# A change to a kernel

A Trainium2 kernel in raw Bass. Each change is traced through the code before it is run; then its result is given, and at the end why.

## The inputs

From the reference program:

~~~python
D_MODEL = 1024
BATCH = 1
SEQ = 512
DEPTH = 1
RWKV_HEAD_DIM = 64
RWKV_HEADS = D_MODEL // (2 * RWKV_HEAD_DIM)
RWKV_WIDTH = RWKV_HEADS * RWKV_HEAD_DIM
DECAY_LORA = 64
ICLR_LORA = 64
GATE_LORA = 128
GN_EPS = 64e-5
N_DIR = 2
DA_HEAD_DIM = 64
DA_HEADS = D_MODEL // (4 * DA_HEAD_DIM)
DA_V_DIM = 2 * DA_HEAD_DIM
DA_QK_WIDTH = DA_HEADS * 2 * DA_HEAD_DIM
DA_V_WIDTH = DA_HEADS * DA_V_DIM
SUBLN_EPS = 1e-5
Q_BLOCK = 128
ROPE_THETA = 500000.0
ROPE_DIM = DA_HEAD_DIM // 4
D_FF = 4 * D_MODEL
PLE_DIM = 256
N_BRANCH = 2
RMS_EPS = 1e-6
RWKV_COLS = 3 * RWKV_WIDTH + N_DIR * DECAY_LORA + N_DIR * ICLR_LORA + GATE_LORA
DA_COLS = 2 * DA_QK_WIDTH + DA_V_WIDTH
GATE_COLS = N_BRANCH * D_MODEL
IN_COLS = RWKV_COLS + DA_COLS + GATE_COLS
CTX_LEN = 256
GRID_W = 64
RET_HEADS = 4
RET_DK = 128
RET_DV = 128
RET_CHUNK = 128
RET_W = RET_HEADS * RET_DV
RET_SCALE = RET_DK ** -0.5
ATT_HEADS = 8
ATT_KV_HEADS = 2
ATT_GROUP = ATT_HEADS // ATT_KV_HEADS
ATT_HD = 64
EPS = 1e-6
def setup_inputs(seed=0):
    out = dict(first_inputs(seed))
    for name, value in second_inputs(seed + 1).items():
        if name != "x":
            out[name + "_2"] = value
    return out
def setup_inputs(seed=0):
    import zlib
    import numpy as np
    out = dict(_drawn_inputs(seed))
    spreads = {}
    factors = {'rwkv_w2': 8.0,
     'rwkv_a2': 7.043,
     'rwkv_k_k': 4.258,
     'rwkv_k_a': 3.56,
     'rwkv_ln_w': 4.355,
     'rwkv_ln_b': 8.0,
     'da_lk1': 5.232,
     'da_lq2': 5.833,
     'da_lk2': 8.0,
     'da_subln_w': 2.758,
     'norm_ple': 8.0,
     'c_ctx_2': 3.975,
     'norm1_g_2': 8.0,
     'norm2_g_2': 22.745,
     'ret_gn_g_2': 8.0,
     'q_norm_g_2': 8.0,
     'k_norm_g_2': 8.0,
     'final_norm_g_2': 7.596}
    for name, (base, spread) in spreads.items():
        noise = np.random.default_rng([zlib.crc32(name.encode()), seed]).standard_normal(out[name].shape)
        drawn = base * np.exp(spread * noise) if base else spread * noise
        out[name] = jnp.asarray(drawn.astype(out[name].dtype))
    for name, factor in factors.items():
        out[name] = (out[name] * factor).astype(out[name].dtype)
    return out
~~~

## The kernel

This version passes the check below. Parts that the changes do not touch are left out, as marked.

~~~python
from contextlib import ExitStack
import numpy as np
import concourse.bass as bass
from concourse import mybir
F32 = mybir.dt.float32
F32R = mybir.dt.float32r
ALU = mybir.AluOpType
ACT = mybir.ActivationFunctionType
AX_X = mybir.AxisListType.X
P = 128
D = 1024
T = 512
TC = 256
KT = D // P
# ... lines 15 to 17 left out
CH = 64
NCH = T // CH
R_TILES = 15
DA_HEADS = 4
FF_GROUPS = 4
# ... lines 23 to 31 left out
KEYS = TC + T
# ... lines 33 to 67 left out
    before = [lambda row, col: row < col, lambda row, col: row > col]
    parts = [before[d](i[:, None] % 64, t64).astype(f) for d in range(2)]
# ... lines 70 to 121 left out
RAW_SLOTS = 4
SPLIT_SLOTS = 3
AHEAD = 2
UNITS_AHEAD = 5
MOD_PARTS = 6
# ... lines 127 to 129 left out
class Job:
    def __init__(self, weight, moving, width=T, unit=None, bank=None):
        self.weight, self.moving, self.width, self.unit, self.bank = weight, moving, width, unit, bank
        self.key = weight if unit is None else (weight, unit)
        self.kt = TILES[weight][2] if unit is None else len(moving)
class Program:
    def __init__(self, nc, ctx, dram):
        self.nc, self.ctx, self.dram = nc, ctx, dram
        self.pair = [ctx.enter_context(nc.psum_tensor(f"pair{i}", [P, 1024], F32)) for i in range(4)]
        self.bank = [self.pair[i // 2][:, 512 * (i % 2):512 * (i % 2) + 512] for i in range(8)]
# ... lines 140 to 144 left out
        self.job_done = self.sem("job_done")
# ... lines 146 to 149 left out
        self.taken = 0
        self.jobs = 0
# ... lines 152 to 158 left out
    def sem(self, name):
        return self.ctx.enter_context(self.nc.semaphore(name))
# ... lines 161 to 165 left out
    def stage_sems_kept(self, prefix, names):
        return {k: self.sem(prefix + k) for k in names}
# ... lines 168 to 174 stand in the diff
                size *= n
            here = at[0]
            at[0] += -(-size // 32) * 32
# ... lines 178 to 183 left out
        for job in jobs:
# ... lines 185 to 199 left out
    def slot_free(self, key):
        n = 1 if key in self.units else 2
        before = [self.half_at[key] + i - 2 * SPLIT_SLOTS for i in range(n)]
        return max([self.last_job[self.half_user[h]] for h in before if h >= 0], default=0)
    def slot(self, key):
        at = self.half_at[key] % (2 * SPLIT_SLOTS)
# ... lines 206 to 229 left out
class Stage:
    jobs = ()
# ... lines 232 to 235 left out
    def before(self, pe, n):
        pass
# ... lines 238 to 243 left out
    def act(self, act, n, bank, done):
        pass
    def dve(self, dve, n, bank, done):
        pass
    def pool(self, pool):
        pass
    def late(self, n):
# ... lines 251 to 253 left out
def gemm_block(pr, hi, lo, stages, first_ahead=(), pe_after=nothing, act_after=nothing, dve_after=nothing, sp_after=nothing,
               sp_between=nothing, between=0, behind=nothing, split_before=0, first_bank=0, sp_first=nothing, pe_first=nothing, pool_first=nothing, act_first=nothing, dve_first=nothing):
    nc = pr.nc
    order = [(stage, n) for stage in stages for n in range(len(stage.jobs))]
    pr.plan([stage.jobs[n] for stage, n in order])
    first, first_split, splits, end = pr.first_job, pr.first_split, len(pr.seq) - pr.first_split, pr.taken
    behind()
    batches, at = [], 0
# ... lines 262 to 367 left out
        self.pr, self.Q, self.out_hi, self.out_lo = pr, Q, out_hi, out_lo
# ... lines 369 to 372 left out
        self.probT, self.oT, self.small, self.lam = (
            scratch("da_" + k, shape) for k, shape in (("probT", [P, TB, T]), ("oT", [P, 4, T]), ("small", [P, 2, 8]), ("lam", [P, 8])))
# ... lines 375 to 403 left out
        pr, nc, s, Q = self.pr, self.pr.nc, self.s, self.Q
# ... lines 405 to 455 left out
        pr, nc, s = self.pr, self.pr.nc, self.s
# ... lines 457 to 499 left out
        pr, nc, s, Q, small = self.pr, self.pr.nc, self.s, self.Q, self.small
# ... lines 501 to 527 left out
        pr, nc, s = self.pr, self.pr.nc, self.s
# ... lines 529 to 553 left out
    def __init__(self, pr, jobs, Q, beside, norm, x_in, consts_in, rstd, start_loads):
        self.pr, self.jobs, self.Q, self.beside, self.norm, self.x_in, self.consts_in, self.rstd = (
            pr, jobs, Q, beside, norm, x_in, consts_in, rstd)
        self.start_loads = start_loads
# ... lines 558 to 608 left out
class Shift(Stage):
    def __init__(self, pr, jobs, U, pad, beside, spill, rstd, gates, activations):
        self.pr, self.jobs, self.U, self.pad, self.beside, self.spill, self.rstd = pr, jobs, U, pad, beside, spill, rstd
        self.gates, self.activations = gates, activations
        self.scaled, self.own, self.added, self.zeroed = (pr.opening("shift_" + k) for k in ("scaled", "own", "added", "zeroed"))
# ... lines 614 to 618 left out
        pr, nc = self.pr, self.pr.nc
# ... lines 620 to 628 left out
    def add(self, dve, n):
        pr, nc, pad, t = self.pr, self.pr.nc, self.pad, RWKV_ORDER[n]
        U = self.U(t)
# ... lines 632 to 656 left out
    def __init__(self, pr, x, x_hi=None, x_lo=None, gain=None):
        self.pr, self.x, self.gain, self.x_hi, self.x_lo = pr, x, gain, x_hi, x_lo
        self.use, self.split = pr.sum_uses, pr.sum_splits
        pr.sum_uses += 1
        pr.sum_splits += gain is not None
    def act(self, act, k):
        if self.gain is not None:
            self.act_hi(act, k)
        self.act_square(act, k)
# ... lines 666 to 668 left out
        pr, nc, u = self.pr, self.pr.nc, self.use
# ... lines 670 to 674 left out
    def dve(self, dve, k):
        if self.gain is not None:
            dve.wait_ge(self.pr.sum_hi, KT * self.split + k + 1)
            self.pr.nc.vector.scalar_tensor_tensor(self.x_lo[:, k, :], self.x[:, k, :], self.gain(k),
                                                   self.x_hi[:, k, :].bitcast(F32), ALU.mult, ALU.subtract)\
                .then_inc(self.pr.sum_lo, 1)
    def dve_add(self, dve, k):
        pr = self.pr
# ... lines 683 to 685 left out
        one = pr.sum_sq[:, 0, :] if k == 1 else pr.sum_acc[:, :]
        pr.nc.vector.tensor_tensor(pr.sum_acc[:, :], one, pr.sum_sq[:, k % 2, :], ALU.add).then_inc(pr.sum_added, 1)
    def pool(self, pool):
        pr, nc, u = self.pr, self.pr.nc, self.use
# ... lines 690 to 701 left out
        pr, nc, u = self.pr, self.pr.nc, self.use
# ... lines 703 to 707 left out
        pr, nc, u = self.pr, self.pr.nc, self.use
# ... lines 709 to 711 left out
        pr, nc, u = self.pr, self.pr.nc, self.use
        act.wait_ge(pr.sum_done, u + 1)
        nc.scalar.activation(rstd, pr.bank[7], ACT.Ln, scale=1.0 / D, bias=pr.eps(0)).then_inc(pr.sum_log, 1)
    def finish_exp(self, act, rstd):
        pr, nc, u = self.pr, self.pr.nc, self.use
        act.wait_ge(pr.sum_log, u + 1)
        nc.scalar.activation(rstd, rstd, ACT.Exp, scale=-0.5).then_inc(pr.sum_rstd, 1)
# ... lines 719 to 728 left out
        self.pr, self.x, self.rstd, self.out_gain, self.first = pr, x, rstd, out_gain, first
# ... lines 730 to 743 left out
        pr, nc = self.pr, self.pr.nc
        k, half = self.steps[i]
# ... lines 746 to 757 left out
        pr, nc, cols = self.pr, self.pr.nc, self.cols(half)
# ... lines 759 to 763 left out
        pr, nc = self.pr, self.pr.nc
# ... lines 765 to 773 left out
        pr, nc, cols = self.pr, self.pr.nc, self.cols(half)
# ... lines 775 to 779 left out
    def dve(self, dve, i):
        for k in self.SCALES.get(self.steps[i], ()):
            self.scale(dve, k, 0)
# ... lines 783 to 788 left out
    def __init__(self, pr, x, hi, lo, gain, shift):
        super().__init__(pr, x, hi, lo, gain)
        self.shift = shift
        self.shift_hi, self.shift_lo = pr.sem("shift_hi"), pr.sem("shift_lo")
# ... lines 793 to 795 left out
        pr, nc, u = self.pr, self.pr.nc, self.use
# ... lines 797 to 799 left out
        x, hi, _ = self.parts(k)
        nc.scalar.activation(hi, x, ACT.Copy, scale=self.gain(k)).then_inc(pr.sum_hi, 1)
# ... lines 802 to 806 left out
        pr, nc = self.pr, self.pr.nc
# ... lines 808 to 813 left out
        x, hi, lo = self.parts(k)
        nc.vector.scalar_tensor_tensor(lo, x, self.gain(k), hi.bitcast(F32), ALU.mult, ALU.subtract).then_inc(pr.sum_lo, 1)
class SplitBefore:
    def __init__(self, pr, hi, lo):
        self.pr, self.w, self.s = pr, pr.taken, len(pr.seq)
        cols, slot = slice(0, TILES[self.w][2] * P), pr.halves // 2 % SPLIT_SLOTS
        self.raw, self.hi, self.lo = pr.raw[:, self.w % RAW_SLOTS, cols], hi[:, slot, cols], lo[:, slot, cols]
    def high(self, act):
        act.wait_ge(*self.pr.landed(self.w))
        self.pr.nc.scalar.copy(self.hi, self.raw).then_inc(self.pr.hi_made, 1)
    def low(self, dve):
        dve.wait_ge(self.pr.hi_made, self.s + 1)
        self.pr.nc.vector.tensor_tensor(self.lo, self.raw, self.hi.bitcast(F32), ALU.subtract).then_inc(self.pr.lo_made, 1)
# ... lines 827 to 835 left out
        self.pr, self.first, self.parts, self.rstd, self.w_hi, self.staged, self.spill = pr, first, parts, rstd, w_hi, staged, spill
        self.hi_made, self.lo_made, self.out, self.stored = (pr.sem("gate_" + k) for k in ("hi", "lo", "out", "stored"))
        self.back = [pr.sem(f"gate_back{i}") for i in range(2)]
        self.tiles, self.point_of, taken = [], {}, 0
# ... lines 840 to 848 left out
        at, pair = self.point_of[j] + 3, self.point_of[j] + 3 - self.start_of_pairs
# ... lines 850 to 861 left out
        pr, nc = self.pr, self.pr.nc
        for at in self.tiles[point]:
# ... lines 864 to 876 left out
    def high(self, act, j):
        pr = self.pr
        act.wait_ge(*pr.landed(self.first + j))
        if j >= 2:
            act.wait_ge(pr.job_done, pr.last_job[self.first + j - 2])
        pr.nc.scalar.copy(self.w_hi[:, j % 2, :], self.weight(j)).then_inc(self.hi_made, 1)
    def low(self, dve, j):
        dve.wait_ge(self.hi_made, j + 1)
        self.pr.nc.vector.tensor_tensor(self.weight_low(j), self.weight(j), self.w_hi[:, j % 2, :].bitcast(F32), ALU.subtract).then_inc(self.lo_made, 1)
    def act(self, act, point):
        pr = self.pr
        for j in range(self.JOBS):
            if self.point_of[j] + 2 == point and j + 2 < self.JOBS:
                self.high(act, j + 2)
    def dve(self, dve, point):
        pr = self.pr
# ... lines 893 to 911 left out
def rwkv_block(pr, U, w_lora, room, spare, gates, back, room_free, earlier, first_weight):
    nc, c = pr.nc, pr.c
    with ExitStack() as ctx:
# ... lines 915 to 941 left out
        TURNED = ((0, "Kt"), (0, "Bh"), (0, "Kh"), (1, "Bh"), (1, "Kh"), (1, "Kt"))
# ... lines 943 to 965 left out
        ORDER = [list(range(NCH)), list(range(NCH))[::-1]]
# ... lines 967 to 1590 left out
        self.pr, self.A, self.B, self.out_hi, self.out_lo = pr, A, B, out_hi, out_lo
# ... lines 1592 to 1596 left out
        self.small, self.qgain = room("at_small", [P, 4, 4]), spare[1]("at_qgain", [P, 1])
# ... lines 1598 to 1606 left out
        self.turned_at, self.added_at = {2: (3,), 4: (4,)}, {1: (2,), 3: (3,), 6: (4,)}
# ... lines 1608 to 1634 left out
        pr, nc, c, s = self.pr, self.pr.nc, self.pr.c, self.s
# ... lines 1636 to 1650 left out
        pr, nc, s = self.pr, self.pr.nc, self.s
# ... lines 1652 to 1663 left out
    def dve(self, dve, h, point):
        pr, nc, s = self.pr, self.pr.nc, self.s
        if (h, point) == (0, 1):
            nc.vector.tensor_scalar(self.qgain[:, :], pr.param("q_norm")(0), ATT_SCALE, None, ALU.mult).then_inc(s["qgain"], 1)
        self.dve_turned(dve, self.turned_in.get((h, point), ()))
        self.dve_added(dve, self.added_in.get((h, point), ()))
    def dve_normed(self, dve, items):
        pr, nc, s = self.pr, self.pr.nc, self.s
# ... lines 1672 to 1694 left out
        pr, nc, s = self.pr, self.pr.nc, self.s
# ... lines 1696 to 1705 left out
        pr, nc, c, s = self.pr, self.pr.nc, self.pr.c, self.s
# ... lines 1707 to 1743 left out
        pr, nc, c, s = self.pr, self.pr.nc, self.pr.c, self.s
# ... lines 1745 to 1779 left out
        pr, nc, c, s = self.pr, self.pr.nc, self.pr.c, self.s
# ... lines 1781 to 1826 left out
        self.pr, self.V = pr, V
# ... lines 1828 to 1867 left out
        for half in range(2):
# ... lines 1869 to 1918 left out
        S = t("scores", [P, 2, TB, T])
        state = t("state", [P, 2, P])
        rstd = decays.turned
# ... lines 1922 to 2085 left out
                    nc.vector.tensor_tensor(out_lo[:, j, :], o[:, j % 2, :], out_hi[:, j, :].bitcast(F32), ALU.subtract).then_inc(s["lo"], 1)
# ... lines 2087 to 2139 left out
    def __init__(self, pr, U, u_gate, g2, rstd, y_hi, y_lo):
        self.pr, self.U, self.u_gate, self.g2, self.rstd, self.y_hi, self.y_lo = pr, U, u_gate, g2, rstd, y_hi, y_lo
        self.first_out, self.summed, self.normed = (pr.passing("ro_" + k) for k in ("first_out", "summed", "normed"))
        (self.landed, self.sg, self.sq, self.var, self.log, self.rstd_made, self.g, self.y, self.hi, self.lo) = (
            pr.passing("ro_" + k) for k in ("in", "sg", "sq", "var", "log", "rstd", "g", "y", "hi", "lo"))
# ... lines 2145 to 2148 left out
        pr, nc, U = self.pr, self.pr.nc, self.U
# ... lines 2150 to 2168 left out
        pr, nc, U = self.pr, self.pr.nc, self.U
# ... lines 2170 to 2189 left out
        pr, nc, U = self.pr, self.pr.nc, self.U
# ... lines 2191 to 2209 left out
    def __init__(self, pr, jobs, G, gates, o_back, beside, load):
        self.pr, self.jobs, self.G, self.gates, self.o_back, self.beside, self.load = pr, jobs, G, gates, o_back, beside, load
        self.sigmoid, self.scaled = pr.passing("merge_sig"), pr.passing("merge_da")
    def before(self, pe, n):
        self.beside.pe(pe, n)
        if n == 0:
            pe.wait_ge(self.o_back, 32)
        if n == 2:
            pe.wait_ge(self.beside.first_out, 1)
        if n == 3:
            pe.wait_ge(self.beside.summed, 1)
# ... lines 2221 to 2231 left out
    def dve(self, dve, n, bank, done):
        self.beside.dve(dve, n)
        dve.wait_ge(self.pr.job_done, done)
        dve.wait_ge(self.sigmoid, n + 1)
        self.pr.nc.vector.tensor_tensor(self.G[:, 8 + n, :], bank, self.G[:, 8 + n, :], ALU.mult).then_inc(self.scaled, 1)
# ... lines 2237 to 2244 left out
    def __init__(self, pr, jobs, G, da, m_hi, m_lo):
        self.pr, self.jobs, self.G, self.da, self.m_hi, self.m_lo = pr, jobs, G, da, m_hi, m_lo
        self.scaled, self.summed, self.hi, self.lo = (pr.passing("merge_" + k) for k in ("rwkv", "sum", "hi", "lo"))
# ... lines 2248 to 2252 left out
    def act(self, act, n, bank, done):
        if n == 0:
            act.wait_ge(self.da.gates.back[0], 16)
            for tile in range(8):
                self.pr.nc.scalar.activation(self.G[:, tile, :], self.G[:, tile, :], ACT.Sigmoid).then_inc(self.da.sigmoid, 1)
        act.wait_ge(self.summed, n + 1)
        self.pr.nc.scalar.copy(self.m_hi[:, n, :], self.G[:, 8 + n, :]).then_inc(self.hi, 1)
    def low(self, dve, n):
        dve.wait_ge(self.hi, n + 1)
        self.pr.nc.vector.tensor_tensor(self.m_lo[:, n, :], self.G[:, 8 + n, :], self.m_hi[:, n, :].bitcast(F32), ALU.subtract)\
            .then_inc(self.lo, 1)
# ... lines 2264 to 2279 left out
    def __init__(self, pr, name, x, moving, norm, gate=None, x_in=None, ready_sem=None):
        self.pr, self.x, self.norm, self.gate, self.x_in, self.ready_sem = pr, x, norm, gate, x_in, ready_sem
        self.jobs = [Job(pr.taken + n, moving) for n in range(KT)]
        self.added = pr.sem(name + "_out")
# ... lines 2284 to 2288 left out
    def act(self, act, n, bank, done):
        if n == KT - 1:
            self.pr.nc.scalar.preload_act_table(ACT.Ln)
        act.wait_ge(self.added, n + 1)
        self.norm.act(act, n)
# ... lines 2294 to 2307 left out
    def __init__(self, *args, last_step, parts_ready, **kwargs):
        super().__init__(*args, **kwargs)
        self.last_step, self.parts_ready = last_step, parts_ready
# ... lines 2311 to 2321 left out
class Modulation:
    def __init__(self, pr, cc, spread, room):
# ... lines 2324 to 2367 left out
    def reduce(self, pe, combo):
# ... lines 2369 to 2371 left out
        at = MOD_PARTS * KT * row + KT * part
# ... lines 2373 to 2377 left out
    def finish(self, dve):
# ... lines 2379 to 2389 left out
        nc.vector.tensor_tensor(pr.gains[:, 3, :], pr.gains[:, 0, :], pr.param_cols("norm_final"), ALU.mult).then_inc(self.made, 1)
# ... lines 2391 to 2393 left out
        nc.vector.tensor_scalar_add(pr.gains[:, 4, :], pr.gains[:, 4, :], RMS_EPS).then_inc(self.made, 1)
# ... lines 2395 to 2410 stand in the diff
    def bank(self, name):
        col = TC * int(name[1])
        return self.pr.bank[4 + "wxyz".index(name[0])][:, col:col + TC]
    def job(self, w, Q, i):
        pr = self.pr
        source, moving, bank = self.UNITS[i]
        if i == 0:
            self.pairs.append(w)
        first, second = pr.raw[:, w % RAW_SLOTS, :], pr.raw[:, (w + 1) % RAW_SLOTS, :]
        raw = {"a11": (first[:, 0:512], pr.landed(w)), "a12": (first[:, 512:1024], pr.landed(w)), "a22": (second[:, 512:1024], pr.landed(w + 1)),
               "s1": (self.sums[0], (self.summed, 4 * Q + 1)), "s2": (self.sums[1], (self.summed, 4 * Q + 2)),
# ... lines 2422 to 2434 stand in the diff
        if Q == 0 and self.UNITS[i][1] in self.turned_ready:
# ... lines 2436 to 2449 stand in the diff
            part = self.parts(Q)[:, t, :]
            self.pr.nc.scalar.activation(part, part, ACT.Relu).then_inc(self.positive, 1)
        for t in range(2):
            part = self.parts(Q)[:, t, :]
# ... lines 2454 to 2474 stand in the diff
            dve.wait_ge(self.joined, 4 * Q + 1)
            nc.vector.tensor_tensor(c[:, 2, :], bank, c[:, 1, :], ALU.add).then_inc(self.joined, 1)
        if i == self.SPREAD:
            dve.wait_ge(self.joined, 4 * Q + 2)
            nc.vector.tensor_tensor(c[:, 1:4:2, :], bank.unsqueeze(1).to_broadcast([P, 2, TC]), c[:, 1:3, :], ALU.add).then_inc(self.joined, 1)
        if i == self.LAST:
            dve.wait_ge(self.joined, 4 * Q + 3)
# ... lines 2482 to 2489 stand in the diff
        pr, nc, w = self.pr, self.pr.nc, self.pairs[Q]
        s1, s2, s4 = self.sums
        first, second = pr.raw[:, w % RAW_SLOTS, :], pr.raw[:, (w + 1) % RAW_SLOTS, :]
        a11, a12, a21, a22 = first[:, 0:512], first[:, 512:1024], second[:, 0:512], second[:, 512:1024]
        source = [source for source, _, _ in self.UNITS]
        def split(name):
            if Q:
                pool.wait_ge(pr.lo_made, pr.split_no[self.pairs[Q - 1], source.index(name)])
# ... lines 2498 to 2500 left out
        nc.gpsimd.tensor_tensor(s1, a21, a22, ALU.add).then_inc(self.summed, 1)
        pool.wait_ge(self.summed, 4 * Q + 1)
        split("s2")
        nc.gpsimd.tensor_tensor(s2, s1, a11, ALU.subtract).then_inc(self.summed, 1)
        nc.gpsimd.tensor_tensor(a21, a11, a21, ALU.subtract).then_inc(self.summed, 1)
        pool.wait_ge(self.summed, 4 * Q + 2)
# ... lines 2507 to 2513 stand in the diff
    halved = 0
    paired = None
    def __init__(self, pr, name, x, moving, f_hi, f_lo, relu, sq, norm, gate=None, modulation=None, mod_from=None, of=None, beside=None):
        self.beside, self.early = beside, nothing
        self.pr, self.x, self.f_hi, self.f_lo, self.relu, self.sq = pr, x, f_hi, f_lo, relu, sq
        self.norm, self.gate, self.modulation, self.mod_from, self.of = norm, gate, modulation, mod_from, of
# ... lines 2520 to 2528 stand in the diff
            order[-3:] = [("down", FF_GROUPS - 1, j, half) for half in range(2) for j in range(KT - 3, KT)]
        weights = [(kind, g, j) for kind, g in ff_order() for j in range(8)]
        self.ups = [sum(k == "up" and half != 0 for k, _, _, half in order[:n]) for n in range(len(order) + 1)]
        self.downs = [sum(k == "down" for k, _, _, _ in order[:n]) for n in range(len(order) + 1)]
        self.jobs = [None if kind == "pair" else Job(pr.taken + weights.index((kind, g, j)), moving if kind == "up" else
                         [(f_hi[:, g % 2, k, self.cols(half)], f_lo[:, g % 2, k, self.cols(half)]) for k in range(KT)],
                         T if half is None else TC) for n, (kind, g, j, half) in enumerate(order)]
# ... lines 2536 to 2542 stand in the diff
            for part, row in modulation.combos:
                step = modulation.steps.index((part, KT - 1, row))
                n = min(m for m in range(len(order)) if len(modulation.steps) * (m + 1) // modulation.spread > step)
                self.due.append(n + 4)
    def cols(self, half):
        return slice(0, T) if half is None else slice(TC * half, TC * half + TC)
# ... lines 2549 to 2555 stand in the diff
            self.of.pe(pe)
        for combo, m in enumerate(self.due):
# ... lines 2558 to 2564 left out
    def act(self, act, n, bank, done):
        nc = self.pr.nc
        kind, g, j, half = self.order[n]
# ... lines 2568 to 2570 left out
                self.of.finish(act, self.pr.rstd[:, 0, :])
        if kind == "up":
# ... lines 2573 to 2584 stand in the diff
            if j == KT - 1:
                nc.scalar.preload_act_table(ACT.Ln)
# ... lines 2587 to 2589 left out
                self.beside.act(act, j)
    def dve(self, dve, n, bank, done):
# ... lines 2592 to 2602 stand in the diff
                self.modulation.begin(dve)
            if self.of is not None:
                self.of.rstd_ready(dve)
        if kind == "up":
            u = self.ups[n]
            if u >= 2:
                dve.wait_ge(self.sq_made, u - 1)
# ... lines 2610 to 2639 left out
    def low(self, dve, u, g, j):
        dve.wait_ge(self.hi, u + 1)
        self.pr.nc.vector.tensor_tensor(self.f_lo[:, g % 2, j, :], self.sq[:, u % 2, :], self.f_hi[:, g % 2, j, :].bitcast(F32), ALU.subtract)\
            .then_inc(self.lo, 1)
# ... lines 2644 to 2657 left out
class ContextNorm:
    def __init__(self, pr, x, sq, rstd, hi, lo):
        self.pr, self.x, self.sq, self.rstd, self.hi, self.lo = pr, x, sq, rstd, hi, lo
        (self.landed, self.squared, self.added, self.summed, self.log, self.rstd_made, self.y_made, self.hi_made, self.lo_made) = (
            pr.sem("ctx_" + k) for k in ("in", "sq", "acc", "sum", "log", "rstd", "y", "hi", "lo"))
# ... lines 2663 to 2665 left out
    def act(self, act, j):
        if j in (4, 5):
            act.wait_ge(self.landed, 16)
            half = slice(4 * (j - 4), 4 * (j - 3))
            self.pr.nc.scalar.activation(self.sq[:, half, :], self.x[:, half, :], ACT.Square).then_inc(self.squared, 1)
    def dve(self, dve):
        dve.wait_ge(self.squared, 2)
        for i, half in enumerate((4, 2, 1)):
            if i:
                dve.wait_ge(self.added, i)
            self.pr.nc.vector.tensor_tensor(self.sq[:, 0:half, :], self.sq[:, 0:half, :], self.sq[:, half:2 * half, :], ALU.add)\
                .then_inc(self.added, 1)
# ... lines 2678 to 2700 left out
    def __init__(self, pr, x, moving, of, modulation, p_raw, p_hi, p_lo, sig, context, acc2):
        self.pr, self.x, self.of, self.modulation, self.context = pr, x, of, modulation, context
        self.p_raw, self.p_hi, self.p_lo, self.sig, self.acc2 = p_raw, p_hi, p_lo, sig, acc2
        self.jobs = [Job(pr.taken + n, moving if n % 2 == 0 else split_parts(p_hi, p_lo, 2)) for n in range(2 * KT)]
        (self.p_in, self.p_hi_made, self.p_lo_made, self.gate, self.sigmoid, self.mul, self.added, self.sq, self.acc2_made) = (
            pr.sem("ple_" + k) for k in ("in", "hi", "lo", "gate", "sig", "mul", "add", "sq", "acc2"))
    def load(self, pool):
        pool.dma_start(self.p_raw[:, :, :], self.pr.dram["p"].rearrange("(k p) t -> p k t", p=P)).then_inc(self.p_in, 16)
    def before(self, pe, n):
        pr, nc = self.pr, self.pr.nc
        if n == 1:
            pe.wait_ge(self.p_lo_made, 1)
            self.of.pe(pe)
            self.context.pe(pe)
# ... lines 2715 to 2789 left out
class SecondIn(Stage):
# ... lines 2791 to 2810 left out
    def before(self, pe, n):
# ... lines 2812 to 2852 left out
    def dve(self, dve, n, bank, done):
        pr, nc = self.pr, self.pr.nc
        if n == 0:
            dve.wait_ge(self.made, 1)
            for k in range(KT + 1):
                if k < KT:
                    if k >= 4:
                        dve.wait_ge(self.lo, k - 3)
                    nc.vector.scalar_tensor_tensor(self.y[:, k % 4, :], self.x[:, k, :], pr.gains[:, 3, k:k + 1], self.factor[:, 0, :],
                                                   ALU.mult, ALU.mult).then_inc(self.y_made, 1)
                if k:
                    dve.wait_ge(self.hi, k)
                    nc.vector.scalar_tensor_tensor(self.a_lo[:, k - 1, :], self.y[:, (k - 1) % 4, :], pr.mod[:, 0, k - 1:k],
                                                   self.a_hi[:, k - 1, :].bitcast(F32), ALU.add, ALU.subtract).then_inc(self.lo, 1)
        k = n - self.SQUARES
        if 1 <= k < KT:
# ... lines 2869 to 2871 left out
            one = pr.sum_sq[:, 0, :] if k == 1 else pr.sum_acc[:, :]
            nc.vector.tensor_tensor(pr.sum_acc[:, :], one, pr.sum_sq[:, k % 2, :], ALU.add).then_inc(self.sq_added, 1)
# ... lines 2874 to 2881 left out
class SecondUp(FeedForward):
    RAW = 3
# ... lines 2884 to 2890 stand in the diff
        (self.turned_raw, self.turned_shift, self.turned_high, self.turned_low) = (
# ... lines 2892 to 2898 stand in the diff
        self.x_hi, self.x_lo, self.y, self.sum_before, self.shifted = x_hi, x_lo, y, before_sum, shifted
        self.y_made, self.y_hi, self.y_lo, self.half_out, self.shift_out, self.shift_in = (
            pr.sem(f"{name}_{k}") for k in ("y", "y_hi", "y_lo", "half", "shift", "shift_in"))
        for n in range(2 * self.RAW):
# ... lines 2903 to 2943 stand in the diff
        return [[n] for n in range(first)] + [[first, first + 1]] + [[n] for n in range(first + 2, len(self.jobs))]
    def before(self, pe, n):
# ... lines 2946 to 2963 left out
    def act(self, act, n, bank, done):
        pr, nc = self.pr, self.pr.nc
        if n == 0:
            self.first_done = done
# ... lines 2968 to 2977 stand in the diff
            act.wait_ge(self.shift_out, u + 1)
            nc.scalar.activation(self.relu[:, u % 2, :], self.relu[:, u % 2, :], ACT.Relu, bias=self.shifted[:, u:u + 1]).then_inc(self.shift_in, 1)
# ... lines 2980 to 2983 left out
    def dve(self, dve, n, bank, done):
        pr, nc = self.pr, self.pr.nc
        if n == 0:
# ... lines 2987 to 2997 stand in the diff
            nc.vector.tensor_tensor(self.shift_step, half[:, 4:8], half[:, 0:4], ALU.subtract).then_inc(self.turned_shift, 1)
# ... lines 2999 to 3007 stand in the diff
        if u >= 2:
            dve.wait_ge(self.sq_made, u - 1)
        if half == 0:
            nc.vector.tensor_copy(self.shifted[:, u:u + 1], bank[:, TC:TC + 1]).then_inc(self.shift_out, 1)
# ... lines 3012 to 3015 left out
def bass_two_blocks(nc, dram, out):
    with ExitStack() as ctx:
# ... lines 3018 to 3031 left out
        pr.mod = pr.tile("mod", [P, 2, 48])
        pr.gains = pr.tile("gains", [P, 5, 8])
# ... lines 3034 to 3038 left out
        pr.sum_sq, pair = pr.tile("norm_sq", [P, 2, T]), pr.tile("norm_pair", [P, 2, T])
        pr.sum_acc, pr.rstd = pair[:, 0, :], pair[:, 1:2, :]
        pr.room_start = -(-(SBUF_END - nc.sbuf_bytes_remaining) // 32) * 32
        U = pr.tile("rwkv_in", [P, R_TILES - 1, T], F32, ctx, side="right")
# ... lines 3043 to 3052 left out
        with ExitStack() as in_scope:
# ... lines 3054 to 3116 left out
            shift = Shift(pr, [Job(pr.taken + 12 + n, h_parts) for n in range(R_TILES)], lambda n: U[:, n, :] if n < R_TILES - 1 else u_gate[:, :], pad, attention, spill, norm_rstd[:, :], gates, activations)
            gemm_block(pr, hi, lo, [da_in, shift], first_ahead=(0, 0, 1), pe_first=warm_up, act_first=table_first, dve_first=derive, pe_after=first_gate, act_after=lambda act: gates.high(act, 1),
                       dve_after=lambda dve: gates.low(dve, 1), sp_after=landed, behind=gates.plan)
        G = pr.room(0, 32)("gates", [P, 2 * KT, T])
# ... lines 3121 to 3152 left out
        f_hi, f_lo = room("ff1_f_hi", [P, 2, KT, T], F32R), room("ff1_f_lo", [P, 2, KT, T], F32R)
# ... lines 3154 to 3164 left out
        A, B = room("att_in", [P, 6, T]), room("att_ctx", [P, 2, TC])
        room = pr.room(86, 128)
        V, W = room("ret_in", [P, 16, T]), room("ret_ctx", [P, 8, TC])
# ... lines 3168 to 3182 left out
        a_hi, a_lo = h_hi, h_lo
# ... lines 3184 to 3188 left out
        norm2 = GainedSum(pr, x, raw_hi, raw_lo, lambda k: pr.gains[:, 2, k:k + 1], pr.mod[:, 0, 24:32])
        norm_out = HalvedSum(pr, "out", x, pr.rstd[:, 0, :], pr.param("final2"), (pr.sum_done, norm2.use + 1))
        out2 = SecondOut(pr, "out2", x, split_parts(a_hi, a_lo, KT), norm2, gate=lambda n: pr.mod[:, 0, 16 + n:17 + n],
                         last_step=last_step, parts_ready=parts_ready)
        pr.taken += KT
# ... lines 3194 to 3207 stand in the diff
            for k in range(KT):
                norm_out.scale(dve, k, 1)
        def store(sp):
            for half in range(2):
                cols = norm_out.cols(half)
                for k in range(0, KT, 2):
# ... lines 3214 to 3220 stand in the diff
        assert pr.taken == len(TILES) == pr.streamed
def columns(v):
# ... lines 3223 to 3228 left out
def lay_out(inputs):
# ... lines 3230 to 3234 left out
    out2 = np.r_[0:512, 512 + heads]
# ... lines 3236 to 3266 left out
def kernel(**inputs):
# ... lines 3268 to 3271 left out
    dram = {k: nc.dram_tensor(f"in_{k}", v.shape, F32, kind="ExternalInput").ap() for k, v in arrays.items()}
# ... lines 3273 to 3276 left out
~~~

## The check

Each version is built for the chip and then run in the instruction-level simulator with its race detector on. The run must end, and the outputs must be finite and agree with the reference within bounds. A version can fail by a data race, a semaphore race, a deadlock, NaN or inf, wrong values, a read of memory that it has not written, or a refusal by the build. The simulator fills memory that was never written with NaN and refuses most reads of bytes that still belong to an earlier tile. The race detector takes semaphore waits and drains, with what follows from them, as order. Queue order serves between TensorE's matmuls and transposes, except in the row-tile case below; on another engine it does not order a compute instruction's write after an earlier compute instruction's read, whatever the distance. It also counts as data races, when nothing orders them, two engines on one PSUM bank and 32-partition quadrant, reads included; two matmuls from different row tiles of one tiling mode into one bank and quadrant; and two Pool instructions in which different Q7 cores both read or both write the same 16 partitions, the cores being counted from each operand's start partition. A wait on an engine's compute instruction covers its earlier compute instructions. Most reads of SBUF or PSUM bytes last written under another tensor's name are refused, padding included.

## Change 1, to the kernel above

~~~diff
--- before.py
+++ after.py
@@ -168,7 +168,7 @@
     def tile(self, name, shape, dtype=F32, ctx=None, side=None):
         return (ctx or self.ctx).enter_context(self.nc.sbuf_tensor(name, shape, dtype, side=side))
     def room(self, start, end):
-        at = [self.room_start + 1024 * start]
+        at = [self.room_start + int(1024 * start)]
         def tile(name, shape, dtype=F32):
             size = 4
             for n in shape[1:]:
@@ -2395,16 +2395,17 @@
     def ready(self, engine):
         engine.wait_ge(self.made, 9)
 class PairedUps:
-    UNITS = (("a11", "b11", "w0"), ("s2", "t2", "x1"), ("a12", "b21", "x0"), ("s3", "t3", "w1"), ("s1", "t1", "y0"), ("s4", "b22", "z0"), ("a22", "t4", "z1"))
+    UNITS = (("a11", "b11", "y0"), ("s2", "t2", "x1"), ("a12", "b21", "x0"), ("s3", "t3", "w0"), ("s1", "t1", "y1"), ("s4", "b22", "z0"), ("a22", "t4", "z1"))
     FIRST, JOIN, NEXT, SPREAD, LAST = 0, 2, 3, 4, 6
-    def __init__(self, pr, name, parts, turned_hi, turned_lo, sums, copy, turned_ready):
+    def __init__(self, pr, name, first, parts, turned_hi, turned_lo, sums, copy, turned_ready):
+        self.first = first
         self.pr, self.sums, self.copy, self.turned_ready = pr, sums, copy, turned_ready
         x_hi, x_lo = parts
-        first, second = slice(0, TC), slice(TC, T)
+        early, late = slice(0, TC), slice(TC, T)
         quarter = lambda k, cols: [(x_hi[:, k + i, cols], x_lo[:, k + i, cols]) for i in range(KT // 2)]
-        self.moving = {"b11": quarter(0, first), "b21": quarter(KT // 2, first), "b22": quarter(KT // 2, second)}
+        self.moving = {"b11": quarter(0, early), "b21": quarter(KT // 2, early), "b22": quarter(KT // 2, late)}
         for t in range(4):
-            self.moving[f"t{t + 1}"] = [(turned_hi[:, t, i, :], turned_lo[:, t, i, :]) for i in range(KT // 2)]
+            self.moving[f"t{t + 1}"] = [(turned_hi[t][:, i, :], turned_lo[t][:, i, :]) for i in range(KT // 2)]
         self.pairs = []
         self.summed, self.copied, self.joined, self.positive, self.squared = (
             pr.sem(f"{name}_{k}") for k in ("w_sum", "copied", "joined", "positive", "squared"))
@@ -2422,13 +2423,17 @@
                "s3": (second[:, 0:512], (self.summed, 4 * Q + 3)), "s4": (self.sums[2], (self.summed, 4 * Q + 4))}
         pr.units[w, i] = raw[source]
         return Job(w, self.moving[moving], TC, unit=i, bank=self.bank(bank))
+    def number(self, g, q):
+        return 4 * (g - self.first) + q
+    def group(self, Q):
+        return Q // 4 + self.first
     def parts(self, Q):
         return (self.ff.relu, self.ff.sq)[Q % 2]
     def quarters(self, Q):
         return self.parts(Q).rearrange("p a (b t) -> p (a b) t", b=2)
     def before(self, pe, Q, i):
         bank = self.UNITS[i][2]
-        if bank == "w1":
+        if bank == "y1":
             pe.wait_ge(self.copied, Q + 1)
         elif Q and bank in ("w0", "x1", "y0", "z0"):
             pe.wait_ge(self.joined, 4 * (Q - 1) + {"w0": 2, "x1": 1, "y0": 3, "z0": 4}[bank])
@@ -2436,14 +2441,14 @@
             pe.wait_ge(*self.turned_ready[self.UNITS[i][1]])
     def act(self, act, Q, i, bank, done):
         if i == self.FIRST:
-            if Q % 4:
-                self.positives(act, Q - 1)
             if Q:
                 act.wait_ge(self.joined, 4 * (Q - 1) + 1)
             act.wait_ge(self.pr.job_done, done)
             self.pr.nc.scalar.copy(self.copy, bank).then_inc(self.copied, 1)
-        if i in (2, 3) and Q % 4:
-            self.high(act, Q - 1, i - 2)
+        if i == 1 and Q % 4:
+            self.positives(act, Q - 1)
+        if i in (3, 4) and Q % 4:
+            self.high(act, Q - 1, i - 3)
     def positives(self, act, Q):
         act.wait_ge(self.joined, 4 * Q + 4)
         for t in range(2):
@@ -2454,21 +2459,21 @@
             act.wait_ge(self.positive, 2 * Q + 1 + t)
             self.pr.nc.scalar.activation(part, part, ACT.Square).then_inc(self.squared, 1)
     def high(self, act, Q, t):
-        ff, g = self.ff, Q // 4 + 1
+        ff, g = self.ff, self.group(Q)
         act.wait_ge(self.squared, 2 * Q + 1 + t)
         if g >= 2:
             act.wait_ge(self.pr.job_done, ff.first_done + ff.last_down[g - 2])
         self.pr.nc.scalar.copy(ff.f_hi[:, g % 2, 2 * (Q % 4) + t, :], self.parts(Q)[:, t, :]).then_inc(ff.hi, 1)
     def dve(self, dve, Q, i, bank, done):
         nc, ff = self.pr.nc, self.ff
-        if i in (3, 4) and Q % 4:
-            self.low(dve, Q - 1, i - 3)
+        if i in (4, 5) and Q % 4:
+            self.low(dve, Q - 1, i - 4)
         dve.wait_ge(self.pr.job_done, done)
         c = self.quarters(Q)
         if i == self.JOIN:
             dve.wait_ge(self.copied, Q + 1)
             if Q < 2:
-                dve.wait_ge(ff.sq_made if Q == 0 else ff.lo, KT)
+                dve.wait_ge(ff.sq_made if Q == 0 else ff.lo, KT * self.first)
             both = self.pr.bank[5].rearrange("p (b t) -> p b t", b=2)
             nc.vector.tensor_tensor(c[:, 0:2, :], both, self.copy.unsqueeze(1).to_broadcast([P, 2, TC]), ALU.add).then_inc(self.joined, 1)
         if i == self.NEXT:
@@ -2482,8 +2487,8 @@
             both = self.pr.bank[7].rearrange("p (b t) -> p b t", b=2)
             nc.vector.tensor_tensor(c[:, 1:3, :], both, c[:, 1:3, :], ALU.add).then_inc(self.joined, 1)
     def low(self, dve, Q, t):
-        ff, g = self.ff, Q // 4 + 1
-        dve.wait_ge(ff.hi, KT + 2 * Q + t + 1)
+        ff, g = self.ff, self.group(Q)
+        dve.wait_ge(ff.hi, KT * self.first + 2 * Q + t + 1)
         self.pr.nc.vector.tensor_tensor(ff.f_lo[:, g % 2, 2 * (Q % 4) + t, :], self.parts(Q)[:, t, :],
                                         ff.f_hi[:, g % 2, 2 * (Q % 4) + t, :].bitcast(F32), ALU.subtract).then_inc(ff.lo, 1)
     def weights(self, pool, Q):
@@ -2507,7 +2512,6 @@
         split("s4")
         nc.gpsimd.tensor_tensor(s4, a12, s2, ALU.subtract).then_inc(self.summed, 1)
     def pool(self, pool):
-        self.ff.pool_turned(pool)
         for Q in range(len(self.pairs)):
             self.weights(pool, Q)
 class FeedForward(Stage):
@@ -2520,9 +2524,9 @@
         self.relu_made, self.sq_made, self.hi, self.lo, self.added = (pr.sem(f"{name}_{k}") for k in ("relu", "sq", "hi", "lo", "added"))
         order = self.order = [(kind, g, j, half) for i, (kind, g) in enumerate(ff_order()) for j in range(8)
                               for half in ((0, 1) if i == 0 and j < self.halved else (None,))
-                              if not (self.paired and kind == "up" and g)]
+                              if not (self.paired and kind == "up" and g >= self.paired.first)]
         if self.paired:
-            for g in range(1, FF_GROUPS):
+            for g in range(self.paired.first, FF_GROUPS):
                 at = min(n for n, (kind, gg, _, _) in enumerate(order) if kind == "down" and gg == g - 1)
                 order[at:at] = [("pair", g, q, i) for q in range(KT // 2) for i in range(len(self.paired.UNITS))]
         if self.halved:
@@ -2536,7 +2540,7 @@
         if self.paired:
             for n, (kind, g, q, i) in enumerate(order):
                 if kind == "pair":
-                    self.jobs[n] = self.paired.job(pr.taken + weights.index(("up", g, 2 * q)), 4 * (g - 1) + q, i)
+                    self.jobs[n] = self.paired.job(pr.taken + weights.index(("up", g, 2 * q)), self.paired.number(g, q), i)
         self.last_down = {g: max(n for n, (k, gg, _, _) in enumerate(order) if k == "down" and gg == g) for g in range(FF_GROUPS)}
         self.due = []
         if modulation is not None:
@@ -2549,7 +2553,7 @@
     def before(self, pe, n):
         kind, g, j, i = self.order[n]
         if kind == "pair":
-            self.paired.before(pe, 4 * (g - 1) + j, i)
+            self.paired.before(pe, self.paired.number(g, j), i)
         if kind == "down" and j == 0:
             pe.wait_ge(self.lo, 8 * (g + 1))
         if n == 1 and self.of is not None:
@@ -2573,12 +2577,12 @@
             act.wait_ge(self.relu_made, self.ups[n] + 1)
             self.square(act, self.ups[n], g, j)
         elif kind == "pair":
-            self.paired.act(act, 4 * (g - 1) + j, half, bank, done)
-        elif self.paired and g < FF_GROUPS - 1 and j < 2:
+            self.paired.act(act, self.paired.number(g, j), half, bank, done)
+        elif self.paired and self.paired.first <= g + 1 < FF_GROUPS and j < 2:
             if j == 0:
-                self.paired.positives(act, 4 * g + 3)
+                self.paired.positives(act, self.paired.number(g + 1, 3))
             for t in range(2 * j):
-                self.paired.high(act, 4 * g + 3, t)
+                self.paired.high(act, self.paired.number(g + 1, 3), t)
         elif g == FF_GROUPS - 1 and self.halved:
             self.norm.act(act, n - len(self.order) + len(self.norm.steps), self.added, self.downs[n] + 1)
         elif g == FF_GROUPS - 1:
@@ -2592,11 +2596,11 @@
         nc, x = self.pr.nc, self.x
         kind, g, j, half = self.order[n]
         if kind == "pair":
-            self.paired.dve(dve, 4 * (g - 1) + j, half, bank, done)
+            self.paired.dve(dve, self.paired.number(g, j), half, bank, done)
             return
-        if self.paired and kind == "down" and g < FF_GROUPS - 1 and j == 1:
+        if self.paired and kind == "down" and self.paired.first <= g + 1 < FF_GROUPS and j == 1:
             for t in range(2):
-                self.paired.low(dve, 4 * g + 3, t)
+                self.paired.low(dve, self.paired.number(g + 1, 3), t)
         dve.wait_ge(self.pr.job_done, done)
         if n == 0:
             if self.modulation is not None:
@@ -2884,7 +2888,7 @@
     SCALED = {2: (0, 1, 2), 3: (3,), 4: (4, 5, 6, 7)}
     SQUARED = {2: 0, 4: 1, 6: 2}
     LOW = {3: 0, 4: 1, 6: 2}
-    TURNED = {8: (0, 1), 9: (2,), 10: (3,)}
+    TURNED = 2
     def __init__(self, pr, name, x, x_hi, x_lo, y, before_sum, shifted, differences, shift_step, paired, *args, **kwargs):
         self.halved = self.RAW
         self.differences, self.shift_step = differences, shift_step
@@ -2892,7 +2896,7 @@
             pr.sem(f"{name}_turned_{k}") for k in ("raw", "shift", "hi", "lo"))
         self.turned_hi, self.turned_lo, sums, copy = paired
         low = lambda n: (self.turned_low, n)
-        self.paired = PairedUps(pr, name, (x_hi, x_lo), self.turned_hi, self.turned_lo, sums, copy,
+        self.paired = PairedUps(pr, name, 2, (x_hi, x_lo), self.turned_hi, self.turned_lo, sums, copy,
                                 {"t1": low(1), "t2": low(5), "t3": low(9), "t4": low(10)})
         self.paired.ff = self
         super().__init__(pr, name, x, split_parts(x_hi, x_lo, KT), *args, **kwargs)
@@ -2903,41 +2907,43 @@
             half, width = self.order[n][3], TC + (2 if n % 2 == 0 else 0)
             self.jobs[n] = Job(self.jobs[n].weight, [(before_sum.x_hi[:, k, half, 0:width], before_sum.x_lo[:, k, half, 0:width])
                                                      for k in range(KT)], width)
-    def pool_turned(self, pool):
-        nc, y, t, h = self.pr.nc, self.y, self.differences, KT // 2
-        first, second = slice(0, TC), slice(TC, T)
-        pool.wait_ge(self.y_made, KT)
-        pool.wait_ge(self.pr.job_done, self.first_job_done + 2 * self.RAW - 1)
-        nc.gpsimd.tensor_tensor(t[:, 0, :, :], y[:, 0:h, second], y[:, 0:h, first], ALU.subtract).then_inc(self.turned_raw, 1)
-        pool.wait_ge(self.turned_raw, 1)
-        nc.gpsimd.tensor_tensor(t[:, 1, :, :], y[:, h:KT, second], t[:, 0, :, :], ALU.subtract).then_inc(self.turned_raw, 1)
-        nc.gpsimd.tensor_tensor(t[:, 2, :, :], y[:, h:KT, second], y[:, 0:h, second], ALU.subtract).then_inc(self.turned_raw, 1)
-        pool.wait_ge(self.turned_raw, 2)
-        nc.gpsimd.tensor_tensor(t[:, 3, :, :], y[:, h:KT, first], t[:, 1, :, :], ALU.subtract).then_inc(self.turned_raw, 1)
+    def turned_at(self, n):
+        kind, g, j, _ = self.order[n]
+        return j if (kind, g) == ("down", self.paired.first - 2) and j < self.TURNED + 4 else None
+    def difference(self, dve, t):
+        nc, y, d, h = self.pr.nc, self.y, self.differences, KT // 2
+        early, late = slice(0, TC), slice(TC, T)
+        one, other = ((y[0][:, :, late], y[0][:, :, early]), (y[1][:, :, late], d[0][:, :, :]), (y[1][:, :, late], y[0][:, :, late]),
+                      (y[1][:, :, early], d[1][:, :, :]))[t]
+        if t in (1, 3):
+            dve.wait_ge(self.turned_raw, t)
+        if t == 0:
+            dve.wait_ge(self.y_made, KT)
+        nc.vector.tensor_tensor(d[t][:, :, :], one, other, ALU.subtract).then_inc(self.turned_raw, 1)
     def turned_shifts(self, t):
         return {1: self.pr.mod[:, 0, 28:32], 2: self.shift_step}.get(t)
     def turned_act(self, act, t):
         nc, shift = self.pr.nc, self.turned_shifts(t)
-        act.wait_ge(self.turned_raw, t + 1)
+        act.wait_ge(self.turned_raw, 4)
         if shift is None:
-            nc.scalar.copy(self.turned_hi[:, t, :, :], self.differences[:, t, :, :]).then_inc(self.turned_high, 1)
+            nc.scalar.copy(self.turned_hi[t][:, :, :], self.differences[t][:, :, :]).then_inc(self.turned_high, 1)
             return
         act.wait_ge(self.turned_shift, 1)
         for i in range(KT // 2):
-            nc.scalar.activation(self.turned_hi[:, t, i, :], self.differences[:, t, i, :], ACT.Identity, bias=shift[:, i:i + 1])\
+            nc.scalar.activation(self.turned_hi[t][:, i, :], self.differences[t][:, i, :], ACT.Identity, bias=shift[:, i:i + 1])\
                 .then_inc(self.turned_high, 1)
     def turned_dve(self, dve, t):
-        nc, shift, hi = self.pr.nc, self.turned_shifts(t), self.turned_hi.bitcast(F32)
+        nc, shift, hi = self.pr.nc, self.turned_shifts(t), self.turned_hi[t][:, :, :].bitcast(F32)
         made = (0, 1, 5, 9)[t]
         if shift is None:
             dve.wait_ge(self.turned_high, made + 1)
-            nc.vector.tensor_tensor(self.turned_lo[:, t, :, :], self.differences[:, t, :, :], hi[:, t, :, :], ALU.subtract)\
+            nc.vector.tensor_tensor(self.turned_lo[t][:, :, :], self.differences[t][:, :, :], hi, ALU.subtract)\
                 .then_inc(self.turned_low, 1)
             return
         dve.wait_ge(self.turned_shift, 1)
         for i in range(KT // 2):
             dve.wait_ge(self.turned_high, made + i + 1)
-            nc.vector.scalar_tensor_tensor(self.turned_lo[:, t, i, :], self.differences[:, t, i, :], shift[:, i:i + 1], hi[:, t, i, :],
+            nc.vector.scalar_tensor_tensor(self.turned_lo[t][:, i, :], self.differences[t][:, i, :], shift[:, i:i + 1], hi[:, i, :],
                                            ALU.add, ALU.subtract).then_inc(self.turned_low, 1)
     def batches(self):
         first = 2 * self.RAW
@@ -2968,10 +2974,11 @@
             self.sum_before.finish(act, pr.rstd[:, 0, :])
         for k in self.SCALED.get(n, ()):
             act.wait_ge(self.y_made, k + 1)
-            nc.scalar.activation(self.x_hi[:, k, :], self.y[:, k, :], ACT.Identity, bias=pr.mod[:, 0, 24 + k:25 + k])\
+            nc.scalar.activation(self.x_hi[:, k, :], self.y[k // 4][:, k % 4, :], ACT.Identity, bias=pr.mod[:, 0, 24 + k:25 + k])\
                 .then_inc(self.y_hi, 1)
-        for t in self.TURNED.get(n, ()):
-            self.turned_act(act, t)
+        at = self.turned_at(n)
+        if at is not None and at >= self.TURNED:
+            self.turned_act(act, at - self.TURNED)
         if n in self.SQUARED:
             u = self.SQUARED[n]
             act.wait_ge(self.relu_made, u + 1)
@@ -2987,11 +2994,11 @@
             self.sum_before.rstd_ready(dve)
         for k in self.SCALED.get(n, ()) + ((KT,) if n == 4 else ()):
             if k < KT:
-                nc.vector.scalar_tensor_tensor(self.y[:, k, :], self.x[:, k, :], pr.gains[:, 2, k:k + 1], pr.rstd[:, 0, :],
+                nc.vector.scalar_tensor_tensor(self.y[k // 4][:, k % 4, :], self.x[:, k, :], pr.gains[:, 2, k:k + 1], pr.rstd[:, 0, :],
                                                ALU.mult, ALU.mult).then_inc(self.y_made, 1)
             if k:
                 dve.wait_ge(self.y_hi, k)
-                nc.vector.scalar_tensor_tensor(self.x_lo[:, k - 1, :], self.y[:, k - 1, :], pr.mod[:, 0, 23 + k:24 + k],
+                nc.vector.scalar_tensor_tensor(self.x_lo[:, k - 1, :], self.y[(k - 1) // 4][:, (k - 1) % 4, :], pr.mod[:, 0, 23 + k:24 + k],
                                                self.x_hi[:, k - 1, :].bitcast(F32), ALU.add, ALU.subtract).then_inc(self.y_lo, 1)
         if n == 0:
             half = pr.mod[:, 0, 24:32]
@@ -2999,9 +3006,13 @@
         if n >= 2 * self.RAW:
             if n in self.LOW:
                 self.low(dve, self.LOW[n], 0, self.LOW[n])
-            for t in self.TURNED.get(n, ()):
-                self.turned_dve(dve, t)
+            at = self.turned_at(n)
+            if at is not None and at >= self.TURNED:
+                self.turned_dve(dve, at - self.TURNED)
             super().dve(dve, n, bank, done)
+            if at is not None and at < self.TURNED:
+                for t in (2 * at, 2 * at + 1):
+                    self.difference(dve, t)
             return
         u, half = self.ups[n], self.order[n][3]
         dve.wait_ge(pr.job_done, done)
@@ -3194,14 +3205,16 @@
         room = pr.room(56, 128)
         relu, sq = room("ff2_relu", [P, 2, T]), room("ff2_sq", [P, 2, T])
         f_hi, f_lo = room("ff2_f_hi", [P, 2, KT, T], F32R), room("ff2_f_lo", [P, 2, KT, T], F32R)
-        room = pr.room(129, 164)
-        turned_hi, turned_lo = (room(f"ff2_turned_{k}", [P, 4, KT // 2, TC], F32R) for k in ("hi", "lo"))
-        sums = (pr.sum_sq[:, 0, :], pr.sum_sq[:, 1, :], room("ff2_w_sum", [P, T])[:, :])
-        small = room("ff2_shift", [P, SecondUp.RAW + 4 + 1])
+        half = KT // 2
+        turned_y = [pr.room(at, at + 8)(f"ff2_y{i}", [P, half, T]) for i, at in enumerate((129, 154))]
+        turned_hi = [pr.room(at, at + 4)(f"ff2_turned_hi{t}", [P, half, TC], F32R) for t, at in enumerate((129, 133, 154, 158))]
+        differences, turned_lo = ([pr.room(137 + 4 * t, 141 + 4 * t)(f"ff2_{k}{t}", [P, half, TC], dtype) for t in range(4)]
+                                  for k, dtype in (("difference", F32), ("turned_lo", F32R)))
+        sums = (pr.sum_sq[:, 0, :], pr.sum_sq[:, 1, :], pr.room(162, 164)("ff2_w_sum", [P, T])[:, :])
+        small = pr.room(153.25, 154)("ff2_shift", [P, SecondUp.RAW + 4 + 1])
         copy = pr.room(0, 16)("ff2_copy", [P, KT, T])[:, 0, TC:T]
-        ff2 = SecondUp(pr, "ff2", x, a_hi, a_lo, pr.room(80, 96)("ff2_y", [P, KT, T]), norm2, small[:, 0:SecondUp.RAW],
-                       pr.room(112, 128)("ff2_differences", [P, 4, KT // 2, TC]), small[:, SecondUp.RAW:SecondUp.RAW + 4],
-                       (turned_hi, turned_lo, sums, copy), f_hi, f_lo,
+        ff2 = SecondUp(pr, "ff2", x, a_hi, a_lo, turned_y, norm2, small[:, 0:SecondUp.RAW], differences,
+                       small[:, SecondUp.RAW:SecondUp.RAW + 4], (turned_hi, turned_lo, sums, copy), f_hi, f_lo,
                        relu, sq, norm_out, gate=lambda n: pr.mod[:, 0, 40 + n:41 + n])
         pr.taken = out2.jobs[0].weight
         def last_scale(dve):
@@ -3214,7 +3227,6 @@
                     sp.wait_ge(norm_out.scaled, KT * half + k + 2)
                     sp.dma_start(x_view(out)[:, k:k + 2, cols], x[:, k:k + 2, cols]).then_inc(stored, 16)
             sp.wait_ge(stored, 16 * KT)
-        ff2.first_job_done = pr.jobs + len(out2.jobs) + 1
         gemm_block(pr, hi, lo, [out2, ff2], pe_after=lambda pe: norm_out.pe(pe, 1), act_after=lambda act: norm_out.factor(act, 1),
                    dve_after=last_scale, sp_after=store, sp_first=sp_work, pool_first=pool_work, pe_first=pe_work, act_first=act_work,
                    dve_first=dve_work)
~~~

### Trace

1. The diff hunk by hunk.
- `room`: the start becomes `int(1024 * start)`, so fractional KiB are allowed.
- `UNITS`: FIRST moves w0→y0, NEXT w1→w0, SPREAD y0→y1. `first` is a new argument, and the turned tiles become lists.
- `number`/`group` replace `4*(g-1)+q` and `Q//4+1`. The wait on `copied` moves to y1.
- ACT: `positives` moves to i==1 and `high` to i 3,4. DVE `low` moves to i 4,5. Counts become `KT * self.first`.
- `pool_turned` leaves the Pool queue.
- `FeedForward`: groups 0 and 1 are plain, 2 and 3 paired.
- `SecondUp`: the differences run on DVE in down 0 (j 0,1), the hi/lo parts at j 2..5, and `y` is two tiles.
- Allocation: y0 129–137, y1 154–162, hi on top of y, differences and lo share 137–153, small at 153.25, w_sum at 162. `first_job_done` goes.

2. Order. Insertion before `down g-1` gives up0, up1, down0, pair2, down1, pair3, down2, down3. Numbers: (2,0)→0, (2,3)→3, (3,0)→4, (3,3)→7; `group(3)`=2, `group(4)`=3. ACT and DVE down hooks with `first <= g+1 < 4` fire for g=1 and 2, calling numbers 3 and 7, each just after its pair group. `ff.hi` reaches 16 after two plain groups, and low(0,0) waits 17, the first paired high. Down2 waits lo 24, complete after number 3's lows in down1 j==1; down3 waits 32, complete after down2 j==1. The counts agree.

3. PSUM bank 6, now y0 and y1. Does PE write y1 while ACT reads y0? `if bank == "y1": pe.wait_ge(self.copied, Q + 1)` holds PE until the copy is done. Then y0 of Q+1 against DVE's SPREAD read of y1: wait 4Q+3 is exactly SPREAD's increment. w0 (bank 4) waits 4(Q-1)+2, which is NEXT; x1 waits JOIN; z0 waits LAST. x0 and z1 follow their partners on PE, and JOIN and LAST read both halves after the later job. A `first_mm` for y1 clears the bank's bits, but the y0 sum is already complete, and the PSUM page of the Trainium skill says that data stay. Q=0 has no wait on y0; the previous users of banks 4–7 and the bank rotation are in omitted lines. x0 and z0 have no Q=0 wait of their own either, so the omitted code has a part in deciding these.

4. The moved `low`: does DVE overwrite a part that low(Q-2) still reads? For Q=2: low(0,0) is issued at (1,4) before SPREAD, low(0,1) at (1,5), where no joined instruction exists. LAST(1) waits joined 7, which is SPREAD(1), so it covers low(0,0) only. JOIN(2) writes `c[:, 0:2]`, which is t=0 alone; that is covered. The part t=1 is first written by NEXT(2), at `c[:, 2, :]`. NEXT waits joined 4·2+1 = 9, which is JOIN(2), issued after low(0,1) on DVE; a wait on JOIN covers it. ACT's reads in `high` precede those lows through `ff.hi`. A middle case, Q=4: low(2,1) at (3,5), then down1's lows and Q=4's JOIN before NEXT, same closure; JOIN(4) also follows LAST(3)'s wait on SPREAD(3). The new stagger stays ordered by one wait.

5. First trips: Q=0 writes `relu`, last read by square 15, and waits sq_made 16. Q=1 writes `sq`, last read by low 15, and waits lo 16. The lines that issue the plain lows (2610 on) are left out, but their operands are unaltered and up1 is an ordinary plain group.

6. Cycles. ACT (Q,0) waits JOIN(Q-1) and job FIRST. ACT (Q,1) waits LAST(Q-1), earlier on DVE. DVE JOIN(Q) waits the copy from ACT (Q,0). DVE (Q,4) waits high(Q-1,0) from ACT (Q,3). No wait points forward, so no deadlock arises there. In down0, ACT j=2 waits `turned_raw` 4, raised by DVE at j=1; DVE j=2 then waits ACT's j=2. PE reaches t2 only after down0, waiting low(5): lo parts count 1, 5, 9, 10 as before.

7. Differences on DVE. t=0 waits `y_made` 8; t=1 waits raw 1 and reads d0; t=2 reads y only; t=3 waits 3 and reads d1, count 2. All four formulas equal the removed Pool ones: late0−early0, late1−d0, late1−late0, early1−d1. Every operand is SBUF, shape [P,4,256], legal for Vector.

8. Aliases. hi tiles 0,1 fill 129–137 over y0; 2,3 fill 154–162 over y1. ACT overwrites y: are all readers done? `act.wait_ge(self.turned_raw, 4)` covers the differences and DVE's earlier x_lo reads. ACT's own reads of y for x_hi raised `y_hi`, which DVE awaited to 8 before x_lo, so they are behind turned_raw too. No later line reads y. For lo over differences, each subtraction writes exactly the bytes it reads; d0 and d1 were consumed by t=1 and t=3 before any lo. In the per-i loops, i+1 is still untouched under the differences' name. PE reads `turned_lo`, fully written. Writer names match.

9. Raw operands. Pool formerly waited for job 5 before writing differences. Now `super().dve` waits down0's `done` first, much later than job 5, so differences at 137–153 cannot overtake PE's reads. f_hi/f_lo slot 1 is now written in up1, again after later jobs. However, y is written at n = 2..4, before the raw jobs end, in 129–137 and 154–162, and shift_step at n=0 at 153.25. Where `raw_hi`/`raw_lo` lie is in omitted lines. They need 8·2·258·4 = 16512 bytes each, if stored densely; 137 plus that is 153.125, just under 153.25. The printed gaps fit a layout that avoids them, but nothing printed proves it.

10. Pool without `pool_turned`. Its first s1 writes `sum_sq[:, 0]`, which norm2 used. The removed wait on y_made gave an order. `weights(0)` reads raw a21, a22, so it needs the landing waits, in omitted lines 2498–2500. The group 2 tile with a21 and a22 lands in a ring of four slots, whose previous tile is down0's sixth; its reload must follow that tile's splits, far behind norm2 on DVE. The order then survives, if the load waits on lo_made; those lines are left out. s4 at 162–164 lies clear of y1.

11. Space: y 2·8192 bytes, each small room 4096 or 2048 bytes, small 32 bytes inside 153.25–154. Nothing exceeds 164. 153.25·1024 = 156928 is a multiple of 32. No remaining printed use of `first_job_done` or the old TURNED dict.

12. Weighing: banks, counts, names and waits close on printed lines, but for the first use of the banks and the lines that issue the plain lows. What also remains is y's early write at 129–137/154–162 against earlier occupants, and Pool's s1 ordering, both on unseen lines. The riskiest new access is ACT's turned_hi over y, closed by `act.wait_ge(self.turned_raw, 4)`. The forecast is a pass, with a data race over y's new home as the alternative.

Verdict before the run: it passes the check (chance of passing: 80 in 100).

### Result

The version passed the check.

## Why change 1 passed

A near version failed with a data race:

~~~text
RaceCondition: Single-core race (core 0)
WRITE(ff2_turned_hi0_12658) without proper synchronization with prior op READ(ff2_y0_12656) which is DVE instruction #1387, but this WRITE is only synchronized with DVE instructions through #1383.
Prior Instruction I-17808 : DVE TensorTensor out=[dt.float32@ff2_difference2_12664_set:[[1024, 128], [1, 1024]]] in=[dt.float32@ff2_y1_12657_set+256:[[2048, 128], [512, 4], [1, 256]], dt.float32@ff2_y0_12656_set+256:[[2048, 128], [512, 4], [1, 256]]] op=AluOpType.subtract  update:S[ff2_turned_raw]++1
[cut]
~~~

From that version to this one:

~~~diff
--- before.py
+++ after.py
@@ -2925,5 +2925,5 @@
     def turned_act(self, act, t):
         nc, shift = self.pr.nc, self.turned_shifts(t)
-        act.wait_ge(self.turned_raw, t + 1)
+        act.wait_ge(self.turned_raw, 4)
         if shift is None:
             nc.scalar.copy(self.turned_hi[t][:, :, :], self.differences[t][:, :, :]).then_inc(self.turned_high, 1)
~~~

The place most easily broken is the new home of `turned_hi`: tiles 0 and 1 lie on the bytes of `ff2_y0` (129 to 137), tiles 2 and 3 on `ff2_y1` (154 to 162). ACT writes there the bytes that DVE's `difference` has as inputs. Difference 0 reads both halves of `y[0]`, but difference 2 reads `y[0]` late again, and 1, 2 and 3 read `y[1]`.

The line that keeps this right is `act.wait_ge(self.turned_raw, 4)`. Each difference adds one, so 4 means all four have finished. By the check's rule that a wait on an engine's compute instruction covers its earlier compute instructions, it also covers DVE's `x_lo` reads of `y`.

The near version waited for `t + 1`. For t = 0 that is 1, which proves difference 0 only. The message names the pair: the write of `ff2_turned_hi0_12658` against the read of `ff2_y0_12656` by I-17808, DVE #1387, whose output is `ff2_difference2_12664`; the write was ordered only through #1383, likely difference 0.

The same wait protects the in-place `turned_lo`: DVE waits `turned_high`, raised after ACT saw 4, so difference 3's read of difference 1 is finished before `turned_lo[1]` overwrites it. Difference 1's read of difference 0 is already covered by DVE's own wait for 3 ahead of difference 3.

The trace in hindsight. The forecast was right. Step 8 decided it: it asked whether every reader of `y` was done before `turned_hi` landed on it, and closed this with the wait for 4, the very line the near version lacked.

Steps 3 and 5 leaned on left-out lines for the first use of the banks and the plain lows. Step 9 guessed the place of `raw_hi` and `raw_lo`, and step 10 assumed the loads' waits and the tile order of `ff_order`. The pass settles these for the simulator: no conflict arose there. On a chip they are not run.

To carry over. When a tile is laid over the inputs of several instructions on another engine, list every instruction that reads those bytes and check that the writer's wait counts the last of them, not just the one whose result it consumes.
